# A change to a kernel

A Trainium2 kernel in Tile. Each change is traced through the code before it is run; then its result is given, and at the end why.

## The inputs

From the reference program:

~~~python
D_MODEL = 1024
BATCH = 1
SEQ = 1024
DEPTH = 1
MLA_HEADS = 8
MLA_Q_LORA = 384
MLA_KV_LORA = 256
MLA_NOPE = 64
MLA_ROPE = 32
MLA_V = 64
MLA_W = MLA_HEADS * MLA_V
ROPE_THETA = 10000.0
Q_BLOCK = 128
MLSTM_HEADS = 4
MLSTM_DH = 128
MLSTM_W = MLSTM_HEADS * MLSTM_DH
MLSTM_CHUNK = 64
CONV_WIDTH = 5
D_FF = 4 * D_MODEL
NORM_EPS = 1e-6
IN_SPLITS = (MLA_Q_LORA, MLA_KV_LORA, MLA_ROPE, MLSTM_W, MLSTM_W, MLSTM_W, MLSTM_W, 4 * MLSTM_HEADS, D_MODEL, D_MODEL)
IN_COLS = MLA_Q_LORA + MLA_KV_LORA + MLA_ROPE + 4 * MLSTM_W + 4 * MLSTM_HEADS + 2 * D_MODEL
kernel_name = "hybrid_mla_mlstm_gated_block"
_drawn_inputs = setup_inputs
def setup_inputs(seed: int = 0) -> dict:
    key = jax.random.key(seed)
    ks = jax.random.split(key, 24)
    def nrm(k, shape, fan_in):
        return jax.random.normal(k, shape, jnp.float32) * (fan_in ** -0.5)
    def gain(k, shape):
        return 1.0 + 0.02 * jax.random.normal(k, shape, jnp.float32)
    x = jax.random.normal(ks[0], (BATCH, SEQ, D_MODEL), jnp.float32)
    offset = jax.random.randint(ks[1], (BATCH, 1), 0, 1024, dtype=jnp.int32)
    positions = jnp.arange(SEQ, dtype=jnp.int32)[None, :] + offset
    fgate_base = jnp.linspace(3.0, 6.0, MLSTM_HEADS, dtype=jnp.float32)
    return {
        "x": x,
        "positions": positions,
        "norm_mix_g": gain(ks[2], (DEPTH, D_MODEL)),
        "w_in": nrm(ks[3], (DEPTH, D_MODEL, IN_COLS), D_MODEL),
        "mla_q_norm_g": gain(ks[4], (DEPTH, MLA_Q_LORA)),
        "mla_w_uq": nrm(ks[5], (DEPTH, MLA_Q_LORA, MLA_HEADS * (MLA_NOPE + MLA_ROPE)), MLA_Q_LORA),
        "mla_kv_norm_g": gain(ks[6], (DEPTH, MLA_KV_LORA)),
        "mla_w_ukv": nrm(ks[7], (DEPTH, MLA_KV_LORA, MLA_HEADS * (MLA_NOPE + MLA_V)), MLA_KV_LORA),
        "mlstm_conv_w": nrm(ks[8], (DEPTH, CONV_WIDTH, 1, 2 * MLSTM_W), CONV_WIDTH),
        "mlstm_conv_b": 0.02 * jax.random.normal(ks[9], (DEPTH, 2 * MLSTM_W), jnp.float32),
        "mlstm_igate_b": 0.1 * jax.random.normal(ks[10], (DEPTH, 2, MLSTM_HEADS), jnp.float32),
        "mlstm_fgate_b": fgate_base + 0.1 * jax.random.normal(ks[11], (DEPTH, 2, MLSTM_HEADS), jnp.float32),
        "mlstm_out_norm_g": gain(ks[12], (DEPTH, MLSTM_W)),
        "w_branch_mla": nrm(ks[13], (DEPTH, MLA_W, D_MODEL), MLA_W),
        "w_branch_mlstm": nrm(ks[14], (DEPTH, MLSTM_W, D_MODEL), MLSTM_W),
        "w_out": nrm(ks[15], (DEPTH, D_MODEL, D_MODEL), D_MODEL),
        "norm_mlp_g": gain(ks[16], (DEPTH, D_MODEL)),
        "w_mlp_up": nrm(ks[17], (DEPTH, D_MODEL, D_FF), D_MODEL),
        "w_mlp_down": nrm(ks[18], (DEPTH, D_FF, D_MODEL), D_FF),
        "norm_final_g": gain(ks[19], (D_MODEL,)),
    }
def setup_inputs(seed=0):
    import zlib
    import numpy as np
    out = dict(_drawn_inputs(seed))
    spreads = {}
    factors = {'norm_mix_g': 5.039,
     'mla_q_norm_g': 8.0,
     'mla_kv_norm_g': 8.0,
     'mlstm_conv_b': 64.0,
     'mlstm_igate_b': 64.0,
     'mlstm_out_norm_g': 37.321,
     'norm_mlp_g': 8.96,
     'norm_final_g': 8.171}
    for name, (base, spread) in spreads.items():
        noise = np.random.default_rng([zlib.crc32(name.encode()), seed]).standard_normal(out[name].shape)
        drawn = base * np.exp(spread * noise) if base else spread * noise
        out[name] = __import__('jax').numpy.asarray(drawn.astype(out[name].dtype))
    for name, factor in factors.items():
        out[name] = (out[name] * factor).astype(out[name].dtype)
    return out
~~~

## The kernel

This version passes the check below. Parts that the changes do not touch are left out, as marked.

~~~python
import math
from contextlib import ExitStack
import numpy as np
import concourse.bass as bass
import concourse.tile as tile
from concourse import mybir
from concourse.masks import make_identity
from concourse._compat import with_exitstack
F32 = mybir.dt.float32
F32R = mybir.dt.float32r
I32 = mybir.dt.int32
AF = mybir.ActivationFunctionType
ALU = mybir.AluOpType
AX = mybir.AxisListType
PSUM = bass.MemoryType.PSUM
P = 128
S = 1024
D = 1024
NT = S // P
KT = D // P
EPS = 1e-6
QL, KVL, ROPE, NOPE, VD = 384, 256, 32, 64, 64
MH = 8
LH, DH = 4, 128
DFF = 4096
IN_COLS = 4784
OFF_CQ, OFF_CKV, OFF_MQ, OFF_MK, OFF_MV, OFF_MO, OFF_MG, OFF_GA, OFF_GB = (
    0, 384, 672, 1184, 1696, 2208, 2720, 2736, 3760)
SCALE = (NOPE + ROPE) ** -0.5
CSC = 0.25 * DH ** -0.5
NEG = -1.0e30
VW = DH + 2
@with_exitstack
def kernel_body(ctx: ExitStack, tc: tile.TileContext, x, positions, norm_mix_g, w_in, mla_q_norm_g,
# ... lines 35 to 39 left out
    const = ctx.enter_context(tc.tile_pool(name="const", bufs=1))
    sm = ctx.enter_context(tc.tile_pool(name="small", bufs=4))
    sl = ctx.enter_context(tc.tile_pool(name="slots", bufs=NSLOT))
    wp = ctx.enter_context(tc.tile_pool(name="wp", bufs=NWR))
    dr = ctx.enter_context(tc.tile_pool(name="dr", bufs=16, space=bass.MemoryType.DRAM))
    psa = ctx.enter_context(tc.tile_pool(name="psa", bufs=2, space=PSUM))
    psb = ctx.enter_context(tc.tile_pool(name="psb", bufs=4, space=PSUM))
    ctx.enter_context(nc.allow_non_contiguous_dma(reason="weight column blocks"))
    cnt = [0]
    def nm(p):
        cnt[0] += 1
        return f"{p}{cnt[0]}"
    def slot(shape, dt=F32, p="s"):
        return sl.tile(shape, dt, tag="s", name=nm(p))
    def small(shape, dt=F32, tag="m", bufs=4):
        return sm.tile(shape, dt, tag=tag, name=nm("m"), bufs=bufs)
    def bankA(p="a"):
        return psa.tile([P, 1024], F32, tag="A", name=nm(p))
    def bankB(p="b"):
        return psb.tile([P, 512], F32, tag="B", name=nm(p))
    def dump(name, ap, dst):
        if name in dbg:
            nc.sync.dma_start(out=dst(dbg[name]), in_=ap)
    def split(h, l, src, scale=None):
        if scale is None:
            nc.scalar.copy(out=h, in_=src)
            nc.vector.tensor_tensor(out=l, in0=src, in1=h.bitcast(F32), op=ALU.subtract)
        else:
            nc.scalar.activation(out=h, in_=src, func=AF.Copy, scale=scale)
            nc.vector.scalar_tensor_tensor(out=l, in0=src, scalar=scale, in1=h.bitcast(F32),
                                           op0=ALU.mult, op1=ALU.subtract)
    plan, where, done = [], {}, {}
    wpos, ahead = [0], [2]
    def plan_w(key, w, cols, K):
        N = sum(n for _, n in cols)
        per = max(1, 1024 // N)
        for k0 in range(0, K // P, per):
            kn = min(per, K // P - k0)
            plan.append((key, [w[k0 * P:(k0 + kn) * P, c:c + n] for c, n in cols], kn, N))
        where[key] = len(plan)
    def get_w(key):
        while wpos[0] < min(len(plan), where[key] + ahead[0]):
            ky, segs, kn, N = plan[wpos[0]]
            wpos[0] += 1
            raw = wp.tile([P, kn, N], F32, tag="wr", name=nm("wr"))
            o = 0
            for ap in segs:
                n = ap.shape[-1]
                nc.sync.dma_start(out=raw[:, :, o:o + n], in_=ap.rearrange("(k p) n -> p k n", p=P))
                o += n
            h = slot([P, kn, N], F32R, "wh")
            l = slot([P, kn, N], F32R, "wl")
            split(h, l, raw)
            done.setdefault(ky, []).extend((h[:, k, :], l[:, k, :]) for k in range(kn))
        return done.pop(key)
    class Tr:
        def __init__(self, kt):
            self.kt = kt
            self.h = [[None] * ((kt + 1) // 2) for _ in range(2)]
            self.l = [[None] * ((kt + 1) // 2) for _ in range(2)]
        def alloc(self, half, j):
            self.h[half][j] = slot([P, 2, 512], F32R, "th")
            self.l[half][j] = slot([P, 2, 512], F32R, "tl")
        def whole(self, half, k):
            return self.h[half][k // 2][:, k % 2, :], self.l[half][k // 2][:, k % 2, :]
        def tile(self, t, k):
            c = slice((t % 4) * P, (t % 4 + 1) * P)
            h, l = self.whole(t // 4, k)
            return h[:, c], l[:, c]
    def nat_mm(ps, tr, t, wts, extra=()):
        n = len(wts)
        for k in range(n):
            xh, xl = tr.tile(t, k)
            wh, wl = wts[k]
            nc.tensor.matmul(out=ps, lhsT=xh, rhs=wh, start=(k == 0), stop=False)
            nc.tensor.matmul(out=ps, lhsT=xh, rhs=wl, start=False, stop=False)
            nc.tensor.matmul(out=ps, lhsT=xl, rhs=wh, start=False, stop=(k == n - 1))
    def tr_mm(ps, tr, wts):
        n = tr.kt
        for k in range(n):
            for half in range(2):
                xh, xl = tr.whole(half, k)
                o = ps[:, half * 512:(half + 1) * 512]
                nc.tensor.matmul(out=o, lhsT=wts[k][0], rhs=xh, start=(k == 0), stop=False)
                nc.tensor.matmul(out=o, lhsT=wts[k][0], rhs=xl, start=False, stop=False)
            for half in range(2):
                xh, _ = tr.whole(half, k)
                o = ps[:, half * 512:(half + 1) * 512]
                nc.tensor.matmul(out=o, lhsT=wts[k][1], rhs=xh, start=False, stop=(k == n - 1))
    wi = w_in[0]
    for h in range(LH):
        cols = [(OFF_MV + h * DH, DH), (OFF_MO + h * DH, DH)]
        plan_w(("vo", h), wi, cols + ([(OFF_MG, 16)] if h == 0 else []), D)
        for i, off in enumerate((OFF_MQ, OFF_MK)):
            plan_w(("qk", h, i), wi, [(off + h * DH, DH)], D)
    for m in range(8):
        plan_w(("ga", m), wi, [(OFF_GA + m * P, P)], D)
    for m in range(8):
        plan_w(("gb", m), wi, [(OFF_GB + m * P, P)], D)
        plan_w(("wb", m), w_branch_mlstm[0], [(m * P, P)], LH * DH)
    plan_w("cq", wi, [(OFF_CQ, QL)], D)
    plan_w("ckv", wi, [(OFF_CKV, KVL + ROPE)], D)
    HD = NOPE + ROPE
    GROUPS = ((0, 1, 2), (3, 4, 5), (6, 7))
    for hs in GROUPS:
        plan_w(("uq", hs[0]), mla_w_uq[0], [(hs[0] * HD, len(hs) * HD)], QL)
        plan_w(("ukv", hs[0]), mla_w_ukv[0], [(hs[0] * P, len(hs) * P)], KVL)
    for m in range(8):
        plan_w(("wa", m), w_branch_mla[0], [(m * P, P)], MH * VD)
    for n in range(2):
        plan_w(("wo", n), w_out[0], [(n * 512, 512)], D)
    FC = 2
    for f0 in range(0, DFF // P, FC):
        for f in range(f0, f0 + FC):
            plan_w(("up", f), w_mlp_up[0], [(f * P, P)], D)
        for f in range(f0, f0 + FC):
            plan_w(("dn", f), w_mlp_down[0][f * P:(f + 1) * P], [(0, D)], P)
    ident = const.tile([P, P], F32, name="ident")
    make_identity(nc, ident)
    identr = const.tile([P, P], F32R, name="identr")
    nc.vector.tensor_copy(out=identr, in_=ident)
    ones_c = const.tile([P, 1], F32, name="ones_c")
    nc.vector.memset(ones_c, 1.0)
    tri, negm = [], []
    for d in range(2):
        t = const.tile([P, P], F32, name=f"tri{d}")
# ... lines 166 to 170 left out
        r = const.tile([P, P], F32R, name=f"neg{d}")
        nc.vector.tensor_scalar(out=r, in0=t, scalar1=-NEG, scalar2=NEG, op0=ALU.mult, op1=ALU.add)
        negm.append(r)
    mhalf = const.tile([P, 16], F32, name="mhalf")
    nc.gpsimd.memset(mhalf, -0.5)
    ebase = const.tile([P, 64], F32, name="ebase")
    nc.gpsimd.memset(ebase, math.e)
    def rstd(mean, n):
        t = small([P, 16], tag="rs0")
        nc.vector.tensor_scalar(out=t[:, :n], in0=mean, scalar1=EPS, scalar2=None, op0=ALU.add)
        r = small([P, 16], tag="rs1")
        nc.gpsimd.tensor_tensor(out=r[:, :n], in0=t[:, :n], in1=mhalf[:, :n], op=ALU.pow)
        return r
# ... lines 184 to 187 left out
    vo, r0 = {}, 0
    for n, ap, k in vec_rows:
        nc.scalar.dma_start(out=stage[r0:r0 + k, :], in_=ap[0].rearrange("(k p) -> k p", p=P))
        vo[n] = r0
# ... lines 192 to 197 left out
    vecs = const.tile([P, 80], F32, name="vecs")
# ... lines 199 to 201 left out
    def vec(n, i):
        return vecs[:, vo[n] + i:vo[n] + i + 1]
    xT = Tr(8)
    for half in range(2):
# ... lines 206 to 225 left out
    pos_i = const.tile([8, P], I32, name="pos_i")
    nc.scalar.dma_start(out=pos_i, in_=positions[0].rearrange("(c p) -> c p", p=P))
    pos_f = const.tile([8, P], F32, name="pos_f")
# ... lines 229 to 231 left out
    posT = const.tile([P, 8], F32, name="posT")
    nc.vector.tensor_copy(out=posT, in_=pp[:, 0:8])
    invf = (np.float64(10000.0) ** (-np.arange(0, ROPE, 2) / ROPE)).astype(np.float32)
    invt = const.tile([P, 16], F32, name="invt")
    for i in range(16):
        nc.gpsimd.memset(invt[:, i:i + 1], float(invf[i]))
    cs = const.tile([P, 2, 8, 16], F32, name="cs")
# ... lines 239 to 257 left out
    bias_bc = const.tile([P, 2, 2, 4], F32, name="bias_bc")
    nc.scalar.dma_start(out=bias_bc[:, 0], in_=mlstm_igate_b.broadcast_to([P, 2, 4]))
    nc.scalar.dma_start(out=bias_bc[:, 1], in_=mlstm_fgate_b.broadcast_to([P, 2, 4]))
    gates = const.tile([P, 2, 2, 8, 4], F32, name="gates")
    G = {}
    def gt(n, shape=(P, 64), dt=F32):
        return const.tile(list(shape), dt, name="g_" + n)
    def gs(gtmp):
        i = [0]
        def take(shape=(P, 64), dt=F32):
            n = int(np.prod(shape[1:]))
            ap = gtmp[0:shape[0], i[0]:i[0] + n]
            i[0] += n
            if len(shape) == 3:
                ap = ap.rearrange("p (a b) -> p a b", a=shape[1])
            return ap
        return take
    def v4(ap):
        return ap.rearrange("p (d c h) -> p d c h", d=2, c=8)
# ... lines 277 to 288 left out
        nc.vector.reciprocal(out=z, in_=z)
# ... lines 290 to 322 left out
        gb = tk2((P, 3, 64))
# ... lines 324 to 363 left out
        G.update(g=v4(g), dec=v4(ex[:, 0]), w=v4(ex[:, 1]), iw=v4(ex[:, 2]), enm=v4(ex[:, 3]), rT=rT, sel=sel)
        for n in ("lf", "b", "g", "mp", "m2"):
            dump("g_" + n, {"lf": lf, "b": b, "g": g, "mp": mp, "m2": m2}[n], lambda o: o)
    def mlstm_in(h):
        wt = get_w(("vo", h))
        N = 2 * DH + (16 if h == 0 else 0)
        v = slot([P, 8, DH], F32, "v")
        th = slot([P, 8, DH], F32, "mo")
        per = 2 if h == 0 else 4
        for t0 in range(0, 8, per):
            pa = bankA()
            pv_ = pa.rearrange("p (t n) -> p t n", t=per)
            for j in range(per):
                nat_mm(pv_[:, j, 0:N], xT, t0 + j, wt)
            if h == 0:
                for j in range(per):
                    nc.vector.tensor_tensor(
                        out=gates[:, :, :, t0 + j, :],
                        in0=pv_[:, j, 256:272].rearrange("p (d i h) -> p i d h", d=2, i=2),
                        in1=bias_bc, op=ALU.add)
            nc.scalar.copy(out=v[:, t0:t0 + per, :], in_=pv_[:, :, 0:DH])
            nc.scalar.activation(out=th[:, t0:t0 + per, :], in_=pv_[:, :, DH:2 * DH], func=AF.Tanh, scale=0.5)
        nc.vector.tensor_scalar(out=th, in0=th, scalar1=1.0, scalar2=None, op0=ALU.add)
        if h == 0:
            gate_chain()
        qk = []
        for i in range(2):
            m = i * 4 + h
            wt = get_w(("qk", h, i))
            pa = bankA()
            tr_mm(pa, xT, wt)
            raw = slot([P, 1024], F32, "raw")
            nc.scalar.copy(out=raw, in_=pa)
            acc = slot([P, 1024], F32, "acc")
            nc.vector.tensor_scalar(out=acc, in0=raw, scalar1=vec("cw", 2 * 8 + m), scalar2=vec("cb", m),
                                    op0=ALU.mult, op1=ALU.add)
            for j in (0, 1, 3, 4):
                o = j - 2
                a, b = max(0, -o), min(S, S - o)
                nc.vector.scalar_tensor_tensor(out=acc[:, a:b], in0=raw[:, a + o:b + o], scalar=vec("cw", j * 8 + m),
                                               in1=acc[:, a:b], op0=ALU.mult, op1=ALU.add)
            nc.scalar.activation(out=raw, in_=acc, func=AF.Tanh, scale=0.5)
            nc.vector.scalar_tensor_tensor(out=acc, in0=raw, scalar=1.0, in1=acc, op0=ALU.add, op1=ALU.mult)
            hh = slot([P, 1024], F32R, "qh")
            ll = slot([P, 1024], F32R, "ql")
            split(hh, ll, acc)
            qk.append((acc, hh, ll))
        return v, th, qk
    def mlstm_core(h, v, th, qk):
        (_, qh, ql), (k2, kh, kl) = qk
        knh = slot([P, 8, DH], F32R, "knh")
        knl = slot([P, 8, DH], F32R, "knl")
# ... lines 416 to 422 left out
        vh = slot([P, 8, VW], F32R, "vh")
# ... lines 424 to 428 left out
        vwh, vwl = [], []
        for q in range(2):
# ... lines 431 to 440 left out
            vwh.append(a)
            vwl.append(b)
        cst = [slot([P, 4, 2, VW], F32, "cst") for _ in range(2)]
        def st(c, d):
            return cst[c // 4][:, c % 4, d, :]
        nc.gpsimd.memset(st(0, 0), 0.0)
        nc.gpsimd.memset(st(7, 1), 0.0)
        for c in range(8):
            pb = bankB()
            o = pb[:, 0:2 * VW]
            a = vwh[c // 4][:, c % 4].rearrange("p d n -> p (d n)")
            b = vwl[c // 4][:, c % 4].rearrange("p d n -> p (d n)")
            nc.tensor.matmul(out=o, lhsT=knh[:, c, :], rhs=a, start=True, stop=False)
            nc.tensor.matmul(out=o, lhsT=knh[:, c, :], rhs=b, start=False, stop=False)
            nc.tensor.matmul(out=o, lhsT=knl[:, c, :], rhs=a, start=False, stop=True)
            if c < 7:
                nc.vector.scalar_tensor_tensor(out=st(c + 1, 0), in0=st(c, 0), scalar=G["dec"][:, 0, c, h:h + 1],
                                               in1=pb[:, 0:VW], op0=ALU.mult, op1=ALU.add)
            if c > 0:
                nc.scalar.copy(out=st(c - 1, 1), in_=pb[:, VW:2 * VW])
        for c in range(7, 0, -1):
            nc.vector.scalar_tensor_tensor(out=st(c - 1, 1), in0=st(c, 1), scalar=G["dec"][:, 1, c, h:h + 1],
                                           in1=st(c - 1, 1), op0=ALU.mult, op1=ALU.add)
# ... lines 464 to 471 left out
        for q in range(2):
# ... lines 473 to 480 left out
            wts = []
# ... lines 482 to 497 left out
            nd = slot([P, 4, 2, VW], F32, "nd")
# ... lines 499 to 520 left out
            den = small([P, 4, 2, 1], tag="den")
# ... lines 522 to 544 left out
            if h % 2 == 0 :
# ... lines 546 to 548 left out
        dump("y_mlstm", y, lambda o, h=h: o[h])
    yT_tr = Tr(4)
    nxt = mlstm_in(0)
    for h in range(LH):
        cur = nxt
        mlstm_core(h, *cur)
        if h + 1 < LH:
            nxt = mlstm_in(h + 1)
    siga, brb = [], []
    for m in range(8):
        pa = bankA()
        tr_mm(pa, xT, get_w(("ga", m)))
        s = slot([P, 1024], F32, "sg")
        nc.scalar.activation(out=s, in_=pa, func=AF.Tanh, scale=0.5)
        nc.vector.tensor_scalar(out=s, in0=s, scalar1=0.5, scalar2=0.5, op0=ALU.mult, op1=ALU.add)
        dt_ = dr.tile([P, 1024], F32, tag="siga", name=nm("da"), bufs=8)
        nc.sync.dma_start(out=dt_, in_=s)
        siga.append(dt_)
    for m in range(8):
        pa = bankA()
        tr_mm(pa, xT, get_w(("gb", m)))
        s = slot([P, 1024], F32, "sg")
        nc.scalar.activation(out=s, in_=pa, func=AF.Tanh, scale=0.5)
        nc.vector.tensor_scalar(out=s, in0=s, scalar1=0.5, scalar2=0.5, op0=ALU.mult, op1=ALU.add)
        pa = bankA()
        tr_mm(pa, yT_tr, get_w(("wb", m)))
        nc.vector.tensor_tensor(out=s, in0=pa, in1=s, op=ALU.mult)
        dt_ = dr.tile([P, 1024], F32, tag="brb", name=nm("db"), bufs=8)
        nc.sync.dma_start(out=dt_, in_=s)
        brb.append(dt_)
        dump("brb", s, lambda o, m=m: o[m])
    cq, ckv = Tr(3), Tr(2)
    krope = const.tile([P, 8, ROPE], F32, name="krope")
    def rope(dst, src, t, hn, eng):
        s4 = src.rearrange("p h (a i) -> p h a i", a=2)
        d4 = dst.rearrange("p h (a i) -> p h a i", a=2)
        cb = cosT[:, t].unsqueeze(1).broadcast_to([P, hn, 16])
        sb = sinT[:, t].unsqueeze(1).broadcast_to([P, hn, 16])
        tmp = small([P, 2, 3, 16], tag="rp", bufs=3)
        for a in range(2):
            eng.tensor_tensor(out=d4[:, :, a, :], in0=s4[:, :, a, :], in1=cb, op=ALU.mult)
            eng.tensor_tensor(out=tmp[:, a, 0:hn], in0=s4[:, :, 1 - a, :], in1=sb, op=ALU.mult)
        for a in range(2):
            eng.tensor_tensor(out=d4[:, :, a, :], in0=d4[:, :, a, :], in1=tmp[:, a, 0:hn],
                              op=ALU.subtract if a == 0 else ALU.add)
    for tr, kn, key, N, g, nrm in ((cq, 3, "cq", QL, "gq", QL), (ckv, 2, "ckv", KVL + ROPE, "gkv", KVL)):
        wt = get_w(key)
        for half in range(2):
# ... lines 597 to 626 left out
    yA = [slot([P, 1024], F32, "yA") for _ in range(4)]
    for heads in GROUPS:
        hn, h0 = len(heads), heads[0]
        wq, wkv = get_w(("uq", h0)), get_w(("ukv", h0))
        QT = [[slot([P, 1024], F32R, "qT") for _ in range(2)] for _ in heads]
        KTt = [[slot([P, 1024], F32R, "kT") for _ in range(2)] for _ in heads]
        VV = [slot([P, 2, hn, 2, VD], F32R, "vv") for _ in range(4)]
        for half in range(2):
            qs, ks = [], []
# ... lines 636 to 653 left out
            for i in range(hn):
# ... lines 655 to 660 left out
        for i, hd in enumerate(heads):
            (qh, ql), (kh, kl) = QT[i], KTt[i]
            for half in range(2):
                Pn = []
                for j in range(4):
                    t = slice((half * 4 + j) * P, (half * 4 + j + 1) * P)
                    pa = bankA()
                    for kk in range(2):
                        o = pa[:, kk * 512:(kk + 1) * 512]
                        c = slice(kk * 512, (kk + 1) * 512)
                        nc.tensor.matmul(out=o, lhsT=qh[0:HD, t], rhs=kh[0:HD, c], start=True, stop=False)
                        nc.tensor.matmul(out=o, lhsT=qh[0:HD, t], rhs=kl[0:HD, c], start=False, stop=False)
                        nc.tensor.matmul(out=o, lhsT=ql[0:HD, t], rhs=kh[0:HD, c], start=False, stop=True)
                    st_ = small([P, 4], tag="st", bufs=12)
                    nc.vector.tensor_reduce(out=st_[:, 0:1], in_=pa, axis=AX.X, op=ALU.max)
                    nc.vector.tensor_scalar(out=st_[:, 1:2], in0=st_[:, 0:1], scalar1=-SCALE, scalar2=None,
                                            op0=ALU.mult)
                    pn = slot([P, 1024], F32, "P")
                    nc.scalar.activation(out=pn, in_=pa, func=AF.Exp, scale=SCALE, bias=st_[:, 1:2],
                                         accum_out=st_[:, 2:3])
                    nc.vector.reciprocal(out=st_[:, 3:4], in_=st_[:, 2:3])
                    nc.gpsimd.tensor_scalar(out=pn, in0=pn, scalar1=st_[:, 3:4], scalar2=1.0, op0=ALU.mult,
                                            op1=ALU.mult)
                    Pn.append(pn)
                po = bankB("av")
                for kt in range(8):
                    pb = bankB()
                    for j in range(4):
                        nc.tensor.transpose(out=pb[:, j * P:(j + 1) * P], in_=Pn[j][:, kt * P:(kt + 1) * P],
                                            identity=ident)
                    pt = slot([P, 2, 512], F32R, "pt")
                    split(pt[:, 0], pt[:, 1], pb)
                    vv = VV[kt // 2][:, kt % 2, i].rearrange("p a d -> p (a d)")
                    nc.tensor.matmul(out=po, lhsT=vv, rhs=pt[:, 0], start=(kt == 0), stop=False)
                    nc.tensor.matmul(out=po, lhsT=vv, rhs=pt[:, 1], start=False, stop=(kt == 7))
                lo, hi = (slice(0, 64), slice(64, 128)) if hd % 2 == 0 else (slice(64, 128), slice(0, 64))
                yo = yA[hd // 2][lo, half * 512:(half + 1) * 512]
                nc.scalar.copy(out=yo, in_=po[hi])
                nc.vector.tensor_tensor(out=yo, in0=po[lo], in1=yo, op=ALU.add)
    for m in range(4):
        dump("y_attn", yA[m], lambda o, m=m: o[m])
    yAt = Tr(4)
    for half in range(2):
# ... lines 704 to 709 left out
    for m in range(8):
# ... lines 711 to 713 left out
        wt = get_w(("wa", m))
# ... lines 715 to 718 left out
        pa = bankA()
        tr_mm(pa, yAt, wt)
        nc.vector.tensor_tensor(out=sa, in0=pa, in1=sa, op=ALU.mult)
        nc.vector.tensor_tensor(out=sa, in0=sa, in1=sb, op=ALU.add)
        for half in range(2):
            a, b = mg.whole(half, m)
            split(a, b, sa[:, half * 512:(half + 1) * 512])
    ahead[0] = 0
    wo = [get_w(("wo", n)) for n in range(2)]
    x2T = Tr(8)
    xm = []
    for half in range(2):
# ... lines 731 to 755 left out
    ahead[0] = 2
    for f0 in range(0, DFF // P, FC):
        hid = []
        for f in range(f0, f0 + FC):
            pa = bankA()
            tr_mm(pa, x2T, get_w(("up", f)))
# ... lines 762 to 767 left out
        wd = [get_w(("dn", f))[0] for f in range(f0, f0 + FC)]
# ... lines 769 to 795 left out
NSLOT, NWR = 42, 3
_INS = ["x", "positions", "norm_mix_g", "w_in", "mla_q_norm_g", "mla_w_uq", "mla_kv_norm_g", "mla_w_ukv",
        "mlstm_conv_w", "mlstm_conv_b", "mlstm_igate_b", "mlstm_fgate_b", "mlstm_out_norm_g", "w_branch_mla",
        "w_branch_mlstm", "w_out", "norm_mlp_g", "w_mlp_up", "w_mlp_down", "norm_final_g"]
def kernel(**inputs):
# ... lines 801 to 804 left out
    for name in _INS:
        a = np.ascontiguousarray(inputs[name])
        arrays[f"in_{name}"] = a
        args.append(nc.dram_tensor(f"in_{name}", a.shape, mybir.dt.from_np(a.dtype), kind="ExternalInput").ap())
    args.append(nc.dram_tensor("out_0", (1, S, D), F32, kind="ExternalOutput").ap())
# ... lines 810 to 814 left out
~~~

## The check

Each version is built for the chip and then run in the instruction-level simulator with its race detector on. The run must end, and the outputs must be finite and agree with the reference within bounds. A version can fail by a data race, a semaphore race, a deadlock, NaN or inf, wrong values, a read of memory that it has not written, or a refusal by the build. The simulator fills memory that was never written with NaN and refuses most reads of bytes that still belong to an earlier tile. Tile gives a tile its slot at its first write; tiles of one tag take their slots in the order in which the code first writes them, while other ready work may be reordered; a deadlock over slots is found when the kernel is built. The race detector takes semaphore waits and drains, with what follows from them, as order. Queue order serves between TensorE's matmuls and transposes, except in the row-tile case below; on another engine it does not order a compute instruction's write after an earlier compute instruction's read, whatever the distance. It also counts as data races, when nothing orders them, two engines on one PSUM bank and 32-partition quadrant, reads included; two matmuls from different row tiles of one tiling mode into one bank and quadrant; and two Pool instructions in which different Q7 cores both read or both write the same 16 partitions, the cores being counted from each operand's start partition. A wait on an engine's compute instruction covers its earlier compute instructions. Most reads of SBUF or PSUM bytes last written under another tensor's name are refused, padding included.

## Change 1, to the kernel above

~~~diff
--- before.py
+++ after.py
@@ -68,30 +68,44 @@
             nc.scalar.activation(out=h, in_=src, func=AF.Copy, scale=scale)
             nc.vector.scalar_tensor_tensor(out=l, in0=src, scalar=scale, in1=h.bitcast(F32),
                                            op0=ALU.mult, op1=ALU.subtract)
-    plan, where, done = [], {}, {}
-    wpos, ahead = [0], [2]
-    def plan_w(key, w, cols, K):
-        N = sum(n for _, n in cols)
-        per = max(1, 1024 // N)
-        for k0 in range(0, K // P, per):
-            kn = min(per, K // P - k0)
-            plan.append((key, [w[k0 * P:(k0 + kn) * P, c:c + n] for c, n in cols], kn, N))
-        where[key] = len(plan)
-    def get_w(key):
-        while wpos[0] < min(len(plan), where[key] + ahead[0]):
-            ky, segs, kn, N = plan[wpos[0]]
-            wpos[0] += 1
-            raw = wp.tile([P, kn, N], F32, tag="wr", name=nm("wr"))
-            o = 0
-            for ap in segs:
-                n = ap.shape[-1]
-                nc.sync.dma_start(out=raw[:, :, o:o + n], in_=ap.rearrange("(k p) n -> p k n", p=P))
-                o += n
-            h = slot([P, kn, N], F32R, "wh")
-            l = slot([P, kn, N], F32R, "wl")
-            split(h, l, raw)
-            done.setdefault(ky, []).extend((h[:, k, :], l[:, k, :]) for k in range(kn))
-        return done.pop(key)
+    class Stream:
+        def __init__(self, ahead=2):
+            self.plan, self.where, self.done, self.pos, self.ahead = [], {}, {}, 0, ahead
+        def add(self, key, w, cols, K):
+            N = sum(n for _, n in cols)
+            per = max(1, 1024 // N)
+            for k0 in range(0, K // P, per):
+                kn = min(per, K // P - k0)
+                self.plan.append((key, [w[k0 * P:(k0 + kn) * P, c:c + n] for c, n in cols], kn, N))
+            self.where[key] = len(self.plan)
+        def fetch(self, upto):
+            while self.pos < min(len(self.plan), upto):
+                ky, segs, kn, N = self.plan[self.pos]
+                self.pos += 1
+                raw = wp.tile([P, kn, N], F32, tag="wr", name=nm("wr"))
+                o = 0
+                for ap in segs:
+                    n = ap.shape[-1]
+                    nc.sync.dma_start(out=raw[:, :, o:o + n], in_=ap.rearrange("(k p) n -> p k n", p=P))
+                    o += n
+                h = slot([P, kn, N], F32R, "wh")
+                l = slot([P, kn, N], F32R, "wl")
+                split(h, l, raw)
+                self.done.setdefault(ky, []).extend((h[:, k, :], l[:, k, :]) for k in range(kn))
+        def get(self, key):
+            self.fetch(self.where[key] + self.ahead)
+            return self.done.pop(key)
+    def weave(*gs):
+        gs = [[g, float(tot), 0.0] for g, tot in gs]
+        while gs:
+            e = min(gs, key=lambda e: e[2] / e[1])
+            try:
+                e[2] += next(e[0])
+            except StopIteration:
+                gs.remove(e)
+    def seq(*gs):
+        for g in gs:
+            yield from g
     class Tr:
         def __init__(self, kt):
             self.kt = kt
@@ -126,34 +140,36 @@
                 xh, _ = tr.whole(half, k)
                 o = ps[:, half * 512:(half + 1) * 512]
                 nc.tensor.matmul(out=o, lhsT=wts[k][1], rhs=xh, start=False, stop=(k == n - 1))
+            yield 1.3
     wi = w_in[0]
+    HD = NOPE + ROPE
+    GROUPS = ((0, 1, 2), (3, 4, 5), (6, 7))
+    FC = 2
+    w_ml, w_ga, w_at, w_mg, w_ff = Stream(), Stream(), Stream(), Stream(), Stream()
     for h in range(LH):
         cols = [(OFF_MV + h * DH, DH), (OFF_MO + h * DH, DH)]
-        plan_w(("vo", h), wi, cols + ([(OFF_MG, 16)] if h == 0 else []), D)
+        w_ml.add(("vo", h), wi, cols + ([(OFF_MG, 16)] if h == 0 else []), D)
         for i, off in enumerate((OFF_MQ, OFF_MK)):
-            plan_w(("qk", h, i), wi, [(off + h * DH, DH)], D)
+            w_ml.add(("qk", h, i), wi, [(off + h * DH, DH)], D)
     for m in range(8):
-        plan_w(("ga", m), wi, [(OFF_GA + m * P, P)], D)
+        w_ga.add(("ga", m), wi, [(OFF_GA + m * P, P)], D)
     for m in range(8):
-        plan_w(("gb", m), wi, [(OFF_GB + m * P, P)], D)
-        plan_w(("wb", m), w_branch_mlstm[0], [(m * P, P)], LH * DH)
-    plan_w("cq", wi, [(OFF_CQ, QL)], D)
-    plan_w("ckv", wi, [(OFF_CKV, KVL + ROPE)], D)
-    HD = NOPE + ROPE
-    GROUPS = ((0, 1, 2), (3, 4, 5), (6, 7))
+        w_ga.add(("gb", m), wi, [(OFF_GB + m * P, P)], D)
+        w_ga.add(("wb", m), w_branch_mlstm[0], [(m * P, P)], LH * DH)
+    w_ga.add("cq", wi, [(OFF_CQ, QL)], D)
+    w_ga.add("ckv", wi, [(OFF_CKV, KVL + ROPE)], D)
     for hs in GROUPS:
-        plan_w(("uq", hs[0]), mla_w_uq[0], [(hs[0] * HD, len(hs) * HD)], QL)
-        plan_w(("ukv", hs[0]), mla_w_ukv[0], [(hs[0] * P, len(hs) * P)], KVL)
+        w_at.add(("uq", hs[0]), mla_w_uq[0], [(hs[0] * HD, len(hs) * HD)], QL)
+        w_at.add(("ukv", hs[0]), mla_w_ukv[0], [(hs[0] * P, len(hs) * P)], KVL)
     for m in range(8):
-        plan_w(("wa", m), w_branch_mla[0], [(m * P, P)], MH * VD)
+        w_mg.add(("wa", m), w_branch_mla[0], [(m * P, P)], MH * VD)
     for n in range(2):
-        plan_w(("wo", n), w_out[0], [(n * 512, 512)], D)
-    FC = 2
+        w_mg.add(("wo", n), w_out[0], [(n * 512, 512)], D)
     for f0 in range(0, DFF // P, FC):
         for f in range(f0, f0 + FC):
-            plan_w(("up", f), w_mlp_up[0], [(f * P, P)], D)
+            w_ff.add(("up", f), w_mlp_up[0], [(f * P, P)], D)
         for f in range(f0, f0 + FC):
-            plan_w(("dn", f), w_mlp_down[0][f * P:(f + 1) * P], [(0, D)], P)
+            w_ff.add(("dn", f), w_mlp_down[0][f * P:(f + 1) * P], [(0, D)], P)
     ident = const.tile([P, P], F32, name="ident")
     make_identity(nc, ident)
     identr = const.tile([P, P], F32R, name="identr")
@@ -364,8 +380,9 @@
         G.update(g=v4(g), dec=v4(ex[:, 0]), w=v4(ex[:, 1]), iw=v4(ex[:, 2]), enm=v4(ex[:, 3]), rT=rT, sel=sel)
         for n in ("lf", "b", "g", "mp", "m2"):
             dump("g_" + n, {"lf": lf, "b": b, "g": g, "mp": mp, "m2": m2}[n], lambda o: o)
+    inp = {}
     def mlstm_in(h):
-        wt = get_w(("vo", h))
+        wt = w_ml.get(("vo", h))
         N = 2 * DH + (16 if h == 0 else 0)
         v = slot([P, 8, DH], F32, "v")
         th = slot([P, 8, DH], F32, "mo")
@@ -375,6 +392,7 @@
             pv_ = pa.rearrange("p (t n) -> p t n", t=per)
             for j in range(per):
                 nat_mm(pv_[:, j, 0:N], xT, t0 + j, wt)
+                yield 2.6
             if h == 0:
                 for j in range(per):
                     nc.vector.tensor_tensor(
@@ -383,15 +401,15 @@
                         in1=bias_bc, op=ALU.add)
             nc.scalar.copy(out=v[:, t0:t0 + per, :], in_=pv_[:, :, 0:DH])
             nc.scalar.activation(out=th[:, t0:t0 + per, :], in_=pv_[:, :, DH:2 * DH], func=AF.Tanh, scale=0.5)
-        nc.vector.tensor_scalar(out=th, in0=th, scalar1=1.0, scalar2=None, op0=ALU.add)
+        nc.gpsimd.tensor_scalar(out=th, in0=th, scalar1=1.0, scalar2=1.0, op0=ALU.add, op1=ALU.mult)
         if h == 0:
             gate_chain()
         qk = []
         for i in range(2):
             m = i * 4 + h
-            wt = get_w(("qk", h, i))
+            wt = w_ml.get(("qk", h, i))
             pa = bankA()
-            tr_mm(pa, xT, wt)
+            yield from tr_mm(pa, xT, wt)
             raw = slot([P, 1024], F32, "raw")
             nc.scalar.copy(out=raw, in_=pa)
             acc = slot([P, 1024], F32, "acc")
@@ -408,9 +426,9 @@
             ll = slot([P, 1024], F32R, "ql")
             split(hh, ll, acc)
             qk.append((acc, hh, ll))
-        return v, th, qk
-    def mlstm_core(h, v, th, qk):
-        (_, qh, ql), (k2, kh, kl) = qk
+        inp[h] = (v, th, qk)
+    def mlstm_core(h):
+        v, th, ((_, qh, ql), (k2, kh, kl)) = inp.pop(h)
         knh = slot([P, 8, DH], F32R, "knh")
         knl = slot([P, 8, DH], F32R, "knl")
         for q in range(2):
@@ -420,13 +438,18 @@
                 nc.tensor.transpose(out=pb[:, c * P:(c + 1) * P], in_=k2[:, cc * P:(cc + 1) * P], identity=ident)
             split(knh[:, q * 4:(q + 1) * 4, :].rearrange("p c d -> p (c d)"),
                   knl[:, q * 4:(q + 1) * 4, :].rearrange("p c d -> p (c d)"), pb)
+            yield 0.45
         vh = slot([P, 8, VW], F32R, "vh")
         vl = slot([P, 8, VW], F32R, "vl")
         split(vh[:, :, 0:DH], vl[:, :, 0:DH], v)
         nc.gpsimd.memset(vh[:, :, DH:DH + 1].bitcast(F32), 1.0)
         nc.gpsimd.memset(vh[:, :, DH + 1:VW].bitcast(F32), 0.0)
         nc.gpsimd.memset(vl[:, :, DH:VW].bitcast(F32), 0.0)
-        vwh, vwl = [], []
+        cst = [slot([P, 4, 2, VW], F32, "cst") for _ in range(2)]
+        def st(c, d):
+            return cst[c // 4][:, c % 4, d, :]
+        nc.gpsimd.memset(st(0, 0), 0.0)
+        nc.gpsimd.memset(st(7, 1), 0.0)
         for q in range(2):
             vw = slot([P, 4, 2, VW], F32, "vw")
             for d in range(2):
@@ -438,26 +461,20 @@
             a = slot([P, 4, 2, VW], F32R, "vwh")
             b = slot([P, 4, 2, VW], F32R, "vwl")
             split(a, b, vw)
-            vwh.append(a)
-            vwl.append(b)
-        cst = [slot([P, 4, 2, VW], F32, "cst") for _ in range(2)]
-        def st(c, d):
-            return cst[c // 4][:, c % 4, d, :]
-        nc.gpsimd.memset(st(0, 0), 0.0)
-        nc.gpsimd.memset(st(7, 1), 0.0)
-        for c in range(8):
-            pb = bankB()
-            o = pb[:, 0:2 * VW]
-            a = vwh[c // 4][:, c % 4].rearrange("p d n -> p (d n)")
-            b = vwl[c // 4][:, c % 4].rearrange("p d n -> p (d n)")
-            nc.tensor.matmul(out=o, lhsT=knh[:, c, :], rhs=a, start=True, stop=False)
-            nc.tensor.matmul(out=o, lhsT=knh[:, c, :], rhs=b, start=False, stop=False)
-            nc.tensor.matmul(out=o, lhsT=knl[:, c, :], rhs=a, start=False, stop=True)
-            if c < 7:
-                nc.vector.scalar_tensor_tensor(out=st(c + 1, 0), in0=st(c, 0), scalar=G["dec"][:, 0, c, h:h + 1],
-                                               in1=pb[:, 0:VW], op0=ALU.mult, op1=ALU.add)
-            if c > 0:
-                nc.scalar.copy(out=st(c - 1, 1), in_=pb[:, VW:2 * VW])
+            for c in range(q * 4, q * 4 + 4):
+                pb = bankB()
+                o = pb[:, 0:2 * VW]
+                ac = a[:, c % 4].rearrange("p d n -> p (d n)")
+                bc = b[:, c % 4].rearrange("p d n -> p (d n)")
+                nc.tensor.matmul(out=o, lhsT=knh[:, c, :], rhs=ac, start=True, stop=False)
+                nc.tensor.matmul(out=o, lhsT=knh[:, c, :], rhs=bc, start=False, stop=False)
+                nc.tensor.matmul(out=o, lhsT=knl[:, c, :], rhs=ac, start=False, stop=True)
+                if c < 7:
+                    nc.vector.scalar_tensor_tensor(out=st(c + 1, 0), in0=st(c, 0), scalar=G["dec"][:, 0, c, h:h + 1],
+                                                   in1=pb[:, 0:VW], op0=ALU.mult, op1=ALU.add)
+                if c > 0:
+                    nc.scalar.copy(out=st(c - 1, 1), in_=pb[:, VW:2 * VW])
+                yield 0.33
         for c in range(7, 0, -1):
             nc.vector.scalar_tensor_tensor(out=st(c - 1, 1), in0=st(c, 1), scalar=G["dec"][:, 1, c, h:h + 1],
                                            in1=st(c - 1, 1), op0=ALU.mult, op1=ALU.add)
@@ -478,6 +495,7 @@
                 nc.tensor.matmul(out=o, lhsT=kh[:, t], rhs=qh[:, t], start=True, stop=False)
                 nc.tensor.matmul(out=o, lhsT=kh[:, t], rhs=ql[:, t], start=False, stop=False)
                 nc.tensor.matmul(out=o, lhsT=kl[:, t], rhs=qh[:, t], start=False, stop=True)
+            yield 1.3
             wts = []
             for d in range(2):
                 pe = bankB()
@@ -495,6 +513,7 @@
                 wt = slot([P, 2, 512], F32R, "wt")
                 split(wt[:, 0], wt[:, 1], ew[:, 1])
                 wts.append(wt)
+                yield 0.45
             nd = slot([P, 4, 2, VW], F32, "nd")
             for c in range(4):
                 cc = q * 4 + c
@@ -518,6 +537,7 @@
                     nc.tensor.matmul(out=o, lhsT=wts[d][:, 1, tc_], rhs=vh[:, cc, :], start=False, stop=True)
                 ndc = nd[:, c].rearrange("p d n -> p (d n)")
                 nc.vector.tensor_tensor(out=ndc, in0=pp_[:, 0:2 * VW], in1=ndc, op=ALU.add)
+                yield 1.0
             den = small([P, 4, 2, 1], tag="den")
             nc.vector.scalar_tensor_tensor(out=den[:, :, :, 0], in0=nd[:, :, :, DH], scalar=-1.0,
                                            in1=nd[:, :, :, DH], op0=ALU.mult, op1=ALU.max)
@@ -542,41 +562,47 @@
             pb = bankB()
             for c in range(4):
                 nc.tensor.transpose(out=pb[:, c * P:(c + 1) * P], in_=y[:, q * 4 + c, :], identity=ident)
-            if h % 2 == 0 :
+            if h % 2 == 0:
                 yT_tr.alloc(q, h // 2)
             a, b = yT_tr.whole(q, h)
             split(a, b, pb, vec("go", h))
+            yield 0.45
         dump("y_mlstm", y, lambda o, h=h: o[h])
     yT_tr = Tr(4)
-    nxt = mlstm_in(0)
-    for h in range(LH):
-        cur = nxt
-        mlstm_core(h, *cur)
-        if h + 1 < LH:
-            nxt = mlstm_in(h + 1)
     siga, brb = [], []
-    for m in range(8):
-        pa = bankA()
-        tr_mm(pa, xT, get_w(("ga", m)))
-        s = slot([P, 1024], F32, "sg")
-        nc.scalar.activation(out=s, in_=pa, func=AF.Tanh, scale=0.5)
-        nc.vector.tensor_scalar(out=s, in0=s, scalar1=0.5, scalar2=0.5, op0=ALU.mult, op1=ALU.add)
-        dt_ = dr.tile([P, 1024], F32, tag="siga", name=nm("da"), bufs=8)
-        nc.sync.dma_start(out=dt_, in_=s)
-        siga.append(dt_)
-    for m in range(8):
-        pa = bankA()
-        tr_mm(pa, xT, get_w(("gb", m)))
-        s = slot([P, 1024], F32, "sg")
-        nc.scalar.activation(out=s, in_=pa, func=AF.Tanh, scale=0.5)
-        nc.vector.tensor_scalar(out=s, in0=s, scalar1=0.5, scalar2=0.5, op0=ALU.mult, op1=ALU.add)
-        pa = bankA()
-        tr_mm(pa, yT_tr, get_w(("wb", m)))
-        nc.vector.tensor_tensor(out=s, in0=pa, in1=s, op=ALU.mult)
-        dt_ = dr.tile([P, 1024], F32, tag="brb", name=nm("db"), bufs=8)
-        nc.sync.dma_start(out=dt_, in_=s)
-        brb.append(dt_)
-        dump("brb", s, lambda o, m=m: o[m])
+    def gate_a():
+        for m in range(8):
+            wt = w_ga.get(("ga", m))
+            pa = bankA()
+            yield from tr_mm(pa, xT, wt)
+            s = slot([P, 1024], F32, "sg")
+            nc.scalar.activation(out=s, in_=pa, func=AF.Tanh, scale=0.5)
+            nc.vector.tensor_scalar(out=s, in0=s, scalar1=0.5, scalar2=0.5, op0=ALU.mult, op1=ALU.add)
+            dt_ = dr.tile([P, 1024], F32, tag="siga", name=nm("da"), bufs=8)
+            nc.sync.dma_start(out=dt_, in_=s)
+            siga.append(dt_)
+    def gate_b():
+        for m in range(8):
+            wt = w_ga.get(("gb", m))
+            pa = bankA()
+            yield from tr_mm(pa, xT, wt)
+            s = slot([P, 1024], F32, "sg")
+            nc.scalar.activation(out=s, in_=pa, func=AF.Tanh, scale=0.5)
+            nc.vector.tensor_scalar(out=s, in0=s, scalar1=0.5, scalar2=0.5, op0=ALU.mult, op1=ALU.add)
+            wt = w_ga.get(("wb", m))
+            pa = bankA()
+            yield from tr_mm(pa, yT_tr, wt)
+            nc.vector.tensor_tensor(out=s, in0=pa, in1=s, op=ALU.mult)
+            dt_ = dr.tile([P, 1024], F32, tag="brb", name=nm("db"), bufs=8)
+            nc.sync.dma_start(out=dt_, in_=s)
+            brb.append(dt_)
+            dump("brb", s, lambda o, m=m: o[m])
+    TIN, TCORE, TMM = 42.0, 16.5, 10.4
+    weave((mlstm_in(0), TIN))
+    for h in range(LH - 1):
+        weave((mlstm_core(h), TCORE), (mlstm_in(h + 1), TIN))
+    weave((mlstm_core(LH - 1), TCORE), (gate_a(), 8 * TMM))
+    weave((gate_b(), 1.0))
     cq, ckv = Tr(3), Tr(2)
     krope = const.tile([P, 8, ROPE], F32, name="krope")
     def rope(dst, src, t, hn, eng):
@@ -592,7 +618,7 @@
             eng.tensor_tensor(out=d4[:, :, a, :], in0=d4[:, :, a, :], in1=tmp[:, a, 0:hn],
                               op=ALU.subtract if a == 0 else ALU.add)
     for tr, kn, key, N, g, nrm in ((cq, 3, "cq", QL, "gq", QL), (ckv, 2, "ckv", KVL + ROPE, "gkv", KVL)):
-        wt = get_w(key)
+        wt = w_ga.get(key)
         for half in range(2):
             cn = []
             ms = small([P, 16], tag="ms")
@@ -625,14 +651,15 @@
                 h_, l_ = tr.whole(half, k)
                 split(h_, l_, pb, vec(g, k))
     yA = [slot([P, 1024], F32, "yA") for _ in range(4)]
-    for heads in GROUPS:
+    qkv = {}
+    def up_proj(heads):
         hn, h0 = len(heads), heads[0]
-        wq, wkv = get_w(("uq", h0)), get_w(("ukv", h0))
+        wq, wkv = w_at.get(("uq", h0)), w_at.get(("ukv", h0))
         QT = [[slot([P, 1024], F32R, "qT") for _ in range(2)] for _ in heads]
         KTt = [[slot([P, 1024], F32R, "kT") for _ in range(2)] for _ in heads]
         VV = [slot([P, 2, hn, 2, VD], F32R, "vv") for _ in range(4)]
         for half in range(2):
-            qs, ks = [], []
+            qs = []
             for j in range(4):
                 t = half * 4 + j
                 pa = bankA()
@@ -651,6 +678,7 @@
                 vt = VV[t // 2][:, t % 2]
                 split(vt[:, :, 0, :], vt[:, :, 1, :], pk[:, :, NOPE:P])
                 qs.append(qk_)
+                yield 2.1
             for i in range(hn):
                 for w, T in ((0, QT), (1, KTt)):
                     pb = bankB()
@@ -658,45 +686,65 @@
                         nc.tensor.transpose(out=pb[0:HD, j * P:(j + 1) * P], in_=qs[j][:, w, i, :], identity=ident)
                     c = slice(half * 512, (half + 1) * 512)
                     split(T[i][0][0:HD, c], T[i][1][0:HD, c], pb[0:HD, :])
+                    yield 0.45
         for i, hd in enumerate(heads):
-            (qh, ql), (kh, kl) = QT[i], KTt[i]
-            for half in range(2):
-                Pn = []
-                for j in range(4):
-                    t = slice((half * 4 + j) * P, (half * 4 + j + 1) * P)
-                    pa = bankA()
-                    for kk in range(2):
-                        o = pa[:, kk * 512:(kk + 1) * 512]
-                        c = slice(kk * 512, (kk + 1) * 512)
-                        nc.tensor.matmul(out=o, lhsT=qh[0:HD, t], rhs=kh[0:HD, c], start=True, stop=False)
-                        nc.tensor.matmul(out=o, lhsT=qh[0:HD, t], rhs=kl[0:HD, c], start=False, stop=False)
-                        nc.tensor.matmul(out=o, lhsT=ql[0:HD, t], rhs=kh[0:HD, c], start=False, stop=True)
-                    st_ = small([P, 4], tag="st", bufs=12)
-                    nc.vector.tensor_reduce(out=st_[:, 0:1], in_=pa, axis=AX.X, op=ALU.max)
-                    nc.vector.tensor_scalar(out=st_[:, 1:2], in0=st_[:, 0:1], scalar1=-SCALE, scalar2=None,
-                                            op0=ALU.mult)
-                    pn = slot([P, 1024], F32, "P")
-                    nc.scalar.activation(out=pn, in_=pa, func=AF.Exp, scale=SCALE, bias=st_[:, 1:2],
-                                         accum_out=st_[:, 2:3])
-                    nc.vector.reciprocal(out=st_[:, 3:4], in_=st_[:, 2:3])
-                    nc.gpsimd.tensor_scalar(out=pn, in0=pn, scalar1=st_[:, 3:4], scalar2=1.0, op0=ALU.mult,
-                                            op1=ALU.mult)
-                    Pn.append(pn)
-                po = bankB("av")
-                for kt in range(8):
-                    pb = bankB()
-                    for j in range(4):
-                        nc.tensor.transpose(out=pb[:, j * P:(j + 1) * P], in_=Pn[j][:, kt * P:(kt + 1) * P],
-                                            identity=ident)
-                    pt = slot([P, 2, 512], F32R, "pt")
-                    split(pt[:, 0], pt[:, 1], pb)
-                    vv = VV[kt // 2][:, kt % 2, i].rearrange("p a d -> p (a d)")
-                    nc.tensor.matmul(out=po, lhsT=vv, rhs=pt[:, 0], start=(kt == 0), stop=False)
-                    nc.tensor.matmul(out=po, lhsT=vv, rhs=pt[:, 1], start=False, stop=(kt == 7))
-                lo, hi = (slice(0, 64), slice(64, 128)) if hd % 2 == 0 else (slice(64, 128), slice(0, 64))
-                yo = yA[hd // 2][lo, half * 512:(half + 1) * 512]
-                nc.scalar.copy(out=yo, in_=po[hi])
-                nc.vector.tensor_tensor(out=yo, in0=po[lo], in1=yo, op=ALU.add)
+            qkv[hd] = (QT[i], KTt[i], VV, i)
+    probs = {}
+    def scores(hd, q):
+        (qh, ql), (kh, kl), _, _ = qkv[hd]
+        probs[hd, q] = []
+        for j in range(2):
+            t = slice((q * 2 + j) * P, (q * 2 + j + 1) * P)
+            pa = bankA()
+            for kk in range(2):
+                o = pa[:, kk * 512:(kk + 1) * 512]
+                c = slice(kk * 512, (kk + 1) * 512)
+                nc.tensor.matmul(out=o, lhsT=qh[0:HD, t], rhs=kh[0:HD, c], start=True, stop=False)
+                nc.tensor.matmul(out=o, lhsT=qh[0:HD, t], rhs=kl[0:HD, c], start=False, stop=False)
+                nc.tensor.matmul(out=o, lhsT=ql[0:HD, t], rhs=kh[0:HD, c], start=False, stop=True)
+            st_ = small([P, 4], tag="st", bufs=12)
+            nc.vector.tensor_reduce(out=st_[:, 0:1], in_=pa, axis=AX.X, op=ALU.max)
+            nc.vector.tensor_scalar(out=st_[:, 1:2], in0=st_[:, 0:1], scalar1=-SCALE, scalar2=None, op0=ALU.mult)
+            pn = slot([P, 1024], F32, "P")
+            nc.scalar.activation(out=pn, in_=pa, func=AF.Exp, scale=SCALE, bias=st_[:, 1:2], accum_out=st_[:, 2:3])
+            nc.vector.reciprocal(out=st_[:, 3:4], in_=st_[:, 2:3])
+            nc.gpsimd.tensor_scalar(out=pn, in0=pn, scalar1=st_[:, 3:4], scalar2=1.0, op0=ALU.mult, op1=ALU.mult)
+            probs[hd, q].append(pn)
+            yield 1.3
+    def values(hd, q):
+        _, _, VV, i = qkv[hd]
+        Pn = probs.pop((hd, q))
+        po = bankB("av")
+        for k2 in range(4):
+            pb = bankB()
+            for k in range(2):
+                for j in range(2):
+                    nc.tensor.transpose(out=pb[:, (k * 2 + j) * P:(k * 2 + j + 1) * P],
+                                        in_=Pn[j][:, (k2 * 2 + k) * P:(k2 * 2 + k + 1) * P], identity=ident)
+            pt = slot([P, 2, 512], F32R, "pt")
+            split(pt[:, 0], pt[:, 1], pb)
+            for k in range(2):
+                kt = k2 * 2 + k
+                vv = VV[kt // 2][:, kt % 2, i].rearrange("p a d -> p (a d)")
+                c = slice(k * 256, (k + 1) * 256)
+                nc.tensor.matmul(out=po[:, 0:256], lhsT=vv, rhs=pt[:, 0, c], start=(kt == 0), stop=False)
+                nc.tensor.matmul(out=po[:, 0:256], lhsT=vv, rhs=pt[:, 1, c], start=False, stop=(kt == 7))
+            yield 0.87
+        lo, hi = (slice(0, 64), slice(64, 128)) if hd % 2 == 0 else (slice(64, 128), slice(0, 64))
+        yo = yA[hd // 2][lo, q * 256:(q + 1) * 256]
+        nc.scalar.copy(out=yo, in_=po[hi, 0:256])
+        nc.vector.tensor_tensor(out=yo, in0=po[lo, 0:256], in1=yo, op=ALU.add)
+    prev = None
+    for heads in GROUPS:
+        weave((up_proj(heads), 1.0))
+        for hd in heads:
+            for q in range(4):
+                if prev is None:
+                    weave((scores(hd, q), 1.0))
+                else:
+                    weave((scores(hd, q), 2.6), (values(*prev), 3.5))
+                prev = (hd, q)
+    weave((values(*prev), 1.0))
     for m in range(4):
         dump("y_attn", yA[m], lambda o, m=m: o[m])
     yAt = Tr(4)
@@ -711,20 +759,19 @@
         if m % 2 == 0:
             for half in range(2):
                 mg.alloc(half, m // 2)
-        wt = get_w(("wa", m))
+        wt = w_mg.get(("wa", m))
         sa = slot([P, 1024], F32, "sa")
         nc.sync.dma_start(out=sa, in_=siga[m])
         sb = slot([P, 1024], F32, "sb")
         nc.sync.dma_start(out=sb, in_=brb[m])
         pa = bankA()
-        tr_mm(pa, yAt, wt)
+        weave((tr_mm(pa, yAt, wt), 1.0))
         nc.vector.tensor_tensor(out=sa, in0=pa, in1=sa, op=ALU.mult)
         nc.vector.tensor_tensor(out=sa, in0=sa, in1=sb, op=ALU.add)
         for half in range(2):
             a, b = mg.whole(half, m)
             split(a, b, sa[:, half * 512:(half + 1) * 512])
-    ahead[0] = 0
-    wo = [get_w(("wo", n)) for n in range(2)]
+    wo = [w_mg.get(("wo", n)) for n in range(2)]
     x2T = Tr(8)
     xm = []
     for half in range(2):
@@ -753,19 +800,18 @@
                 nc.tensor.transpose(out=pb[:, j * P:(j + 1) * P], in_=xn[j][:, k * P:(k + 1) * P], identity=ident)
             h_, l_ = x2T.whole(half, k)
             split(h_, l_, pb, vec("gmlp", k))
-    ahead[0] = 2
     for f0 in range(0, DFF // P, FC):
         hid = []
         for f in range(f0, f0 + FC):
             pa = bankA()
-            tr_mm(pa, x2T, get_w(("up", f)))
+            weave((tr_mm(pa, x2T, w_ff.get(("up", f))), 1.0))
             r = slot([P, 1024], F32, "u")
             nc.scalar.activation(out=r, in_=pa, func=AF.Relu)
             nc.vector.tensor_tensor(out=r, in0=pa, in1=r, op=ALU.mult)
             a, b = slot([P, 1024], F32R, "hh"), slot([P, 1024], F32R, "hl")
             split(a, b, r)
             hid.append((a, b))
-        wd = [get_w(("dn", f))[0] for f in range(f0, f0 + FC)]
+        wd = [w_ff.get(("dn", f))[0] for f in range(f0, f0 + FC)]
         last = f0 + FC == DFF // P
         if last:
             gf = slot([P, 1024], F32, "gf")
~~~

### Trace

1. Hunks in diff order.
- `plan_w`/`get_w` become class `Stream`, each with `ahead=2`; tags "wr" (3 slots) and "s" (42 slots). `weave` and `seq` added.
- `tr_mm` yields per k; the plan splits into `w_ml`, `w_ga`, `w_at`, `w_mg`, `w_ff`.
- `mlstm_in` becomes a generator; `th + 1` moves to GpSimd; results go in `inp`.
- `mlstm_core`: yields; `cst` memsets move up; the c loop moves inside the q loop.
- `gate_a`, `gate_b`; `mlstm_core(h)` is woven with `mlstm_in(h + 1)`, the last core with `gate_a`. Tags "s", "A" (2 slots), "B" (4).
- Attention splits into `up_proj`, `scores`, `values`; queries in 4 quarters of 256; `po[:, 0:256]`.
- `ahead[0] = 0` before "wo" is removed; later `tr_mm` calls are wrapped in `weave`.

2. Does every generator run? Each `tr_mm` call sits under `yield from` or `weave`; `nat_mm` has no yield. `inp[h]` is set when `mlstm_in(h)` ends, one weave before `inp.pop(h)`. `scores(hd, q)` fills `probs` in a weave before the one in which `values` pops it. All are driven.

3. New GpSimd operand: `nc.gpsimd.tensor_scalar(out=th, in0=th, ...)`. `th` is an F32 SBUF slot, all 8 rows written by the Tanh activations, in place from partition 0. (th + 1) * 1 equals the old value. Legal.

4. Merged c loop. c = 0 reads `st(0, 0)`, now memset earlier; c = 3 writes `st(4, 0)` in `cst[1]`, read at c = 4 in q = 1; c = 7 copies into `st(6, 1)`. `st(7, 1)` is memset before the backward loop. `ac`, `bc` come from the current q, index c % 4. Same values as before.

5. `values` indices. For k2 = 1, k = 1, j = 0: `pb[:, 256:384]` gets `Pn[0][:, 384:512]`, key block kt = 3. The slice `c = 256:512` holds key block 3 for both query tiles. `start` only at kt = 0, `stop` at kt = 7; `po` is its own bank. `yo` covers `q * 256`, matching tiles q*2, q*2+1. Only columns 0:256 of `po` are read. Correct.

6. PSUM slots under weaving. `scores` uses only tag A, freed by its Exp; `values` holds `po` plus a rotating `pb` in 4 B slots. `mlstm_in` can hold one A tile across yields, with a second slot left. Any A use in the left-out lines of `mlstm_core` is not guessed at.

7. Do 42 "s" slots suffice in `weave((mlstm_core(h), TCORE), (mlstm_in(h + 1), TIN))`? Plan sizes: ("vo", h≥1) has N = 256, per = 4, 2 entries; each ("qk") has 1 entry; each entry takes 2 slots. `xT = Tr(8)` holds 2 × 4 × 2 = 16 slots throughout. After `get(("qk", h, 1))` with ahead 2, both ("vo", h+1) entries are fetched: 4 slots. At the weave's start for h = 0: xT 16, `v`, `th` 2, `acc`, `hh`, `ll` for q and k 6 (q's `acc` has no later reader: 5), vo 4. Total 27 from the printed tiles. For h = 2, `yT_tr` adds 4 slots (two `alloc` calls at h = 0), so 31.

8. Run the weave by fraction, h = 2. Core goes first: `knh`, `knl` (33), fraction 0.027. `mlstm_in(3)` calls `get(("vo", 3))`, fetching both qk entries: +4 (37), then yields at 0.062. Core q = 1 transposes finish `k2` (36), 0.055. Next core step: `vh`, `vl` (38), `v` freed (37), two `cst` by memset (39), `vw` (40), `vwh`, `vwl` (42), `vw` freed (41); fractions 0.075, 0.095, 0.115, 0.135 over c = 0..3. `mlstm_in` meanwhile reaches 0.124, then 0.186, still inside t0 = 0. After c = 3 the q = 0 pair frees (39); q = 1 takes `vw`, a, b (42), then 41. c = 4, 5, 6 bring 0.155, 0.175, 0.195. `mlstm_in` yields j = 3 at 0.248. c = 7 frees the pair and `knh`, `knl` (37). So far the count touches 42 without exceeding it.

9. Continue h = 2. Lines 464 to 471, 482 to 497 and 522 to 544 are partly left out, so only printed tiles are counted. Live: xT 16, yT 4, `th`, `qh`, `ql`, `kh`, `kl` 5, `vh`, `vl` 2, `cst` 2, vo 4, qk 4 = 37. The score step yields at 0.293. `mlstm_in` then first writes its `v` and `th` (39). Core d = 0 writes `ew` and `wt`; d = 1 again; `ew` is assumed a slot only by its use `ew[:, 1]`, so it is left out: `wt` × 2 gives 41, `nd` 42. The fraction at the end of q = 0 is about (4.84 + 0.9 + 4 + 0.45)/16.5 = 0.62. vo frees once all 8 `nat_mm` are done, at 20.8/42 = 0.495, near the third `nd` step (38). Then `get(("qk", 3, 0))`: for h = 2 nothing remains to fetch; for h = 0 and 1 it fetches the first ("vo", h+2) entry.

10. What printed tiles were omitted at that peak? `y`, indexed `y[:, q * 4 + c, :]`, spans both q. `cst` is F32 while the state matmuls elsewhere use split operands; those lines are left out. At h = 1 the same count holds, since yT already has 4 slots: 42 at `nd` from printed tiles alone, before `y`, `ew` or anything in 464 to 471. Any one more slot tile live at `nd`, before the vo release (0.495), makes 43. Tiles of tag "s" are first written in code order, so the 43rd waits for a release. The vo weights could release through matmuls of `mlstm_in`, but the `nat_mm` calls j = 2 and 3 of t0 = 4 come later in code; ready work may be reordered, so they might run early and free 4 slots. That gives slack, but after it `raw`, `acc`, `hh`, `ll` and the next prefetch (4 slots for h = 1) arrive while core q = 1 holds `wt` × 2, `nd`, `y`: xT 16, yT 4, core 9 + 4, new `v`, `th` 2, qk1 2, vo 4, `acc`/`hh`/`ll` 3 = 44 once ordered, less whatever core frees first.

11. Later phases. At the group change, `prev` keeps `VV` (4) and 2 `pn`; `up_proj` needs QT 6, KTt 6, VV 4, weights up to 12 with prefetch, `cq`/`ckv` 14, `yA` 4: about 46 at peak, since `values(*prev)` follows `up_proj` in code and needs new `pt` slots ordered after them. Weights: uq 1 entry, ukv 1 (per = 2), so 4 plus 4 prefetched: 14 + 4 + 6 + 8 + 16 = 48 less unwritten `yA` 3, plus `qk_` tiles unseen. That exceeds 42, with releases behind ordered first writes: old VV and `pn` free only via `pt`.

12. Weighing. Values, operands and indices hold. Slot demand on tag "s" reaches or passes 42 in the mLSTM weave and passes it at the second `up_proj`, where the freeing `values` needs a slot written later in order. The forecast is a slot deadlock found at build.

Verdict before the run: it deadlocks (chance of passing: 12 in 100).

### Result

The version deadlocked.

~~~text
DeadlockException: Deadlock detected!
Tile wr1375_8854 (needed by I-8855, InstDMACopy from kernel.py::89) is waiting for a slot of tag 'wr' of pool 'wp' (bufs=3); all of that tag's slots are held by wr1363_8801, wr1366_8807, wr1369_8813.
Tile qk969_6676 (needed by I-6688, InstTensorCopy from kernel.py::676) is waiting for a slot of tag 's' of pool 'slots' (bufs=42); all of that tag's slots are held by P911_6397, P921_6448, kT936_6484, kT937_6485, kT938_6486, kT939_6487, kT940_6488, kT941_6489, qT930_6478, qT931_6479, qT932_6480, qT933_6481, qT934_6482, qT935_6483, th617_4690, th621_4706, th633_4832, th637_4848, th656_5012, th673_5177, tl618_4691, tl622_4707, tl634_4833, tl638_4849, tl657_5013, tl674_5178, vv705_5233, vv706_5234, vv707_5235, vv708_5236, vv942_6490, vv943_6491, wh688_5211, wh691_5217, wh925_6468, wh928_6474, wl6 [cut]
Tile a976_6722 (needed by I-6723, InstMatmult from kernel.py::128) is waiting for a slot of tag 'A' of pool 'psa' (bufs=2); all of that tag's slots are held by a968_6660, a972_6691.
If the tiles on a line above must be live at the same time, raise bufs= for their tag or give some of them another tag.
  line 856, in kernel: with tile.TileContext(nc) as tc:
~~~

## Trying a fix

Step 11 found it. `qk969_6676` waits on tag 's' while `P911`, `P921` and `vv705` to `vv708` are held for `values(*prev)`, written after `up_proj`; the holder list is cut after `wl6`. The 'wr' and 'A' lines follow. The repair must drain `prev` before `up_proj`.

~~~diff
--- before.py
+++ after.py
@@ -737,4 +737,7 @@
     prev = None
     for heads in GROUPS:
+        if prev is not None:
+            weave((values(*prev), 1.0))
+            prev = None
         weave((up_proj(heads), 1.0))
         for hd in heads:
~~~

Draining first releases two P tiles and four old VV tiles before the second group's tiles claim slots. The printed peak becomes Q and K 12, VV 4, `cq` and `ckv` 12, weights 8, `yA` 2 and `qk_` 4: exactly 42, as in the passing kernel. The margin is zero, but left-out lines were in that kernel too. Within a group, at most 34 held tiles plus four P leave at least four for `pt`. A hidden fault in the later streams remains a small risk. Chance of passing: 88 in 100.

The patched version passed the check.

The pass confirms that freeing the six old tiles first is enough; the patched version was not run on a chip. The patch cures the fault and gives up one weave at each group change: the last quarter's `values` with the next group's first `scores`. "The repair must drain `prev` before `up_proj`" is too strong: those six tiles need only be freed before the fifth `qk_` tile, so `values(*prev)` could be woven into the first `half`, which was not run.

## Why change 1 failed

The deciding rule comes from the check's description: tiles of one tag are first written in code order, so a `pt` written after `up_proj` cannot overtake its tiles. Before the change, every head's value matmuls stood in the code before the next group's tiles, so the old `VV` and `pn` tiles were released without any slot that those later tiles had to get first.

On a chip. The build stops while the instructions are being ordered, so no program exists and nothing reaches a chip.

The trace in hindsight. Step 11 decided it: old `VV` and `pn` free only through `pt`, ordered behind `up_proj`. Its "weights up to 12" is false: uq 1 entry, ukv 1, prefetch uq 1 and ukv 1 make 4 entries, 8 slots, and the message lists four `wh` tiles. "ukv 1 (per = 2)" and "4 plus 4 prefetched" are true: `("ukv", 3)` has N = 384, per = 2 and two k blocks, so it is one entry. "Unwritten `yA` 3" is false: heads 0 and 1 have written `yA[0]` and head 2 has written `yA[1]`, so 2 are unwritten. "`cq`/`ckv` 14" is false: `Tr(3)` has 8 tiles and `Tr(2)` has 4, and the message lists 12 `th`/`tl` tiles. "About 46" is not the sum of the items listed before it, which is 52. The corrected sum is 12 + 2 + 6 + 8 + 16 = 44 without counting any `qk_` tile, still above 42; where the build stopped, only two of the four new VV tiles had been written, which makes 42. Step 10's total of 44 led to no deadlock; that overflow suspicion, repeated in step 12, is settled, as the patched version keeps the mLSTM weave and passes. Steps 9 and 10 rested on left-out lines, and so did step 8 where it frees `v` before `vw` is filled, since the lines that fill `vw` are not printed.

To carry over. When a change defers a consumer past the next stage's allocations on a shared pool tag, count the tiles the deferred work still holds plus the next stage's tiles against `bufs`. Check also whether the deferred work itself needs a new tile of that tag, written later in code order.
